# A change to a kernel

A Trainium2 kernel in Tile for eight cores. Each change is traced through the code before it is run; then its result is given, and at the end why.

## The inputs

From the reference program:

~~~python
D_MODEL = 1024
BATCH = 1
SEQ = 1024
DEPTH = 1
CHUNK = 64
EPS = 1e-6
D_MIX = D_MODEL
SB_HEADS = 8
SB_HEAD_DIM = 64
SB_WIDTH = SB_HEADS * SB_HEAD_DIM
SB_QBLOCK = 128
GDN_HEADS = 4
GDN_HEAD_DIM = 128
GDN_WIDTH = GDN_HEADS * GDN_HEAD_DIM
CONV_WIDTH = 4
SB_QKV_COLS = 3 * SB_WIDTH
GDN_QKV_COLS = 3 * GDN_WIDTH
GDN_GATE_COLS = GDN_WIDTH
IN_COLS = SB_QKV_COLS + GDN_QKV_COLS + GDN_GATE_COLS + 2 * GDN_HEADS
PEER_HEADS = 8
N_KEYS = 128
N_EXPERTS = N_KEYS * N_KEYS
PEER_TOPK = 16
PEER_QDIM = 256
PEER_HALF = PEER_QDIM // 2
PEER_TOKEN_BLOCK = 128
kernel_name = "hybrid_sbattn_gdn_peer_layer"
_drawn_inputs = setup_float32
def setup_float32(seed: int = 0) -> dict:
    key = jax.random.key(0)
    ks = jax.random.split(key, 18)
    f32 = jnp.float32
    nrm = lambda k, shape, sc: jax.random.normal(k, shape, f32) * sc
    dt = jnp.exp(jax.random.uniform(ks[8], (DEPTH, GDN_HEADS), f32, np.log(1e-3), np.log(1e-1)))
    return {
        "x": jax.random.normal(ks[0], (BATCH, SEQ, D_MODEL), f32),
        "norm1_w": 1.0 + nrm(ks[1], (DEPTH, D_MODEL), 0.02),
        "w_in": nrm(ks[2], (DEPTH, D_MODEL, IN_COLS), D_MODEL ** -0.5),
        "sb_q_norm_w": 1.0 + nrm(ks[3], (DEPTH, SB_HEAD_DIM), 0.02),
        "sb_k_norm_w": 1.0 + nrm(ks[4], (DEPTH, SB_HEAD_DIM), 0.02),
        "sb_out_norm_w": 1.0 + nrm(ks[5], (DEPTH, SB_WIDTH), 0.02),
        "gdn_conv_w": nrm(ks[6], (DEPTH, CONV_WIDTH, GDN_QKV_COLS), CONV_WIDTH ** -0.5),
        "gdn_a_log": jnp.log(jax.random.uniform(ks[7], (DEPTH, GDN_HEADS), f32, 1.0, 16.0)),
        "gdn_dt_bias": dt + jnp.log(-jnp.expm1(-dt)),
        "gdn_out_norm_w": 1.0 + nrm(ks[9], (DEPTH, GDN_HEAD_DIM), 0.02),
        "w_out": nrm(ks[10], (DEPTH, D_MIX, D_MODEL), D_MIX ** -0.5),
        "norm2_w": 1.0 + nrm(ks[11], (DEPTH, D_MODEL), 0.02),
        "peer_w_q": nrm(ks[12], (DEPTH, D_MODEL, PEER_HEADS * PEER_QDIM), D_MODEL ** -0.5),
        "peer_sub_keys_1": nrm(ks[13], (DEPTH, PEER_HEADS, N_KEYS, PEER_HALF), PEER_HALF ** -0.5),
        "peer_sub_keys_2": nrm(ks[14], (DEPTH, PEER_HEADS, N_KEYS, PEER_HALF), PEER_HALF ** -0.5),
        "peer_u": nrm(ks[15], (DEPTH, N_EXPERTS, D_MODEL), D_MODEL ** -0.5),
        "peer_v": nrm(ks[16], (DEPTH, N_EXPERTS, D_MODEL), PEER_TOPK ** -0.5),
    }
def setup_float32(seed=0):
    import zlib
    import numpy as np
    out = dict(_drawn_inputs(seed))
    spreads = {}
    factors = {'sb_q_norm_w': 5.4,
     'sb_k_norm_w': 6.286,
     'sb_out_norm_w': 10.346,
     'gdn_out_norm_w': 15.937,
     'norm2_w': 13.164}
    for name, (base, spread) in spreads.items():
        noise = np.random.default_rng([zlib.crc32(name.encode()), seed]).standard_normal(out[name].shape)
        drawn = base * np.exp(spread * noise) if base else spread * noise
        out[name] = __import__('jax').numpy.asarray(drawn.astype(out[name].dtype))
    for name, factor in factors.items():
        out[name] = (out[name] * factor).astype(out[name].dtype)
    return out
def setup_inputs():
    return {k: jnp.asarray(v).astype(jnp.bfloat16) for k, v in setup_float32(0).items()}
~~~

## The kernel

This version passes the check below. Parts that the changes do not touch are left out, as marked.

~~~python
from contextlib import ExitStack
import ml_dtypes
import numpy as np
import concourse.bass as bass
from concourse import mybir
from concourse.kernels.custom_comms.mesh import (
    tile_mesh_allgather_device,
    tile_mesh_alltoall_device,
    tile_mesh_reducescatter_device,
)
F32 = mybir.dt.float32
F16 = mybir.dt.float16
BF = mybir.dt.bfloat16
U32 = mybir.dt.uint32
AF = mybir.ActivationFunctionType
ALU = mybir.AluOpType
AX = mybir.AxisListType
EPS = 1e-6
GROUPS = [list(range(8))]
DBG = None
def input_shard_spec():
    all8 = ("core_a", "core_b", "hbm")
    return {
        "peer_u": (None, all8, None),
        "peer_v": (None, all8, None),
        "gdn_a_log": (None, ("core_a", "core_b")),
        "gdn_dt_bias": (None, ("core_a", "core_b")),
    }
def _consts():
    i = np.arange(128)
    p, f = i[:, None], i[None, :]
    c16 = [np.eye(128)]
# ... lines 33 to 55 stand in the diff
def bc_last(ap, n):
    return ap.unsqueeze(2).to_broadcast([ap.shape[0], ap.shape[1], n])
def kernel(tc, ins, outs):
    nc = tc.nc
    PE, ACT, DVE, POOL, SP = nc.tensor, nc.scalar, nc.vector, nc.gpsimd, nc.sync
    out = outs[0][0]
    pid = nc.partition_id()
    x = ins["x"][0]
    w_in = ins["w_in"][0]
    PS = bass.MemoryType.PSUM
    es = ExitStack()
    base = es.enter_context(tc.tile_pool(name="base", bufs=1))
    c16n, cbfn, c32n = _consts()
    c16 = base.tile([128, c16n.shape[1]], F16, name="c16")
    cbf = base.tile([128, cbfn.shape[1]], BF, name="cbf")
# ... lines 71 to 80 stand in the diff
    DVE.memset(lnq[:], float(np.log(128.0**-0.5)))
    one = base.tile([128, 1], F32, name="one")
    DVE.memset(one[:], 1.0)
    mhalf = base.tile([128, 16], F32, name="mhalf")
    DVE.memset(mhalf[:], -0.5)
    wfull = base.tile([128, 8, 128], F32, name="wfull")
    xown = base.tile([128, 1024], BF, name="xown")
    osend = base.tile([128, 8, 128], F32, name="osend")
    n2w = base.tile([128, 1024], BF, name="n2w")
    pid2 = pid // 2
    wv = w_in.rearrange("(k p) c -> p k c", p=128)
    right0 = ExitStack()
    UTp = right0.enter_context(tc.tile_pool(name="utp", bufs=1, side="right", reuse_waits="tile"))
    UT = UTp.tile([128, 8, 2048], BF, name="UT")
    right = ExitStack()
    A = right.enter_context(tc.tile_pool(name="ra", bufs=1, side="right"))
    pa = ExitStack()
    G = pa.enter_context(tc.tile_pool(name="g", bufs=1))
    US = pa.enter_context(tc.tile_pool(name="us", bufs=4))
    W16 = A.tile([128, 8, 520], F16, name="W16")
    wraw = W16[:].bitcast(BF)
    wg16 = A.tile([128, 8, 512], F16, name="wg16")
    wgraw = wg16[:].bitcast(BF)
# ... lines 104 to 140 stand in the diff
    PO = ps1.enter_context(tc.tile_pool(name="po", bufs=1, space=PS))
    def pjt(*shape):
        t = PJ.tile([128, 512], F32, name="pj")
        if len(shape) == 2:
            return t[:, 0 : shape[0] * shape[1]].rearrange("p (a b) -> p a b", a=shape[0])
        return t[:, 0 : shape[0]] if shape else t[:]
    ss1 = base.tile([128, 1], F32, name="ss1")
    rs1 = base.tile([128, 1], F32, name="rs1")
    xn = A.tile([128, 1024], F16, name="xn")
    hTo = A.tile([128, 8, 128], F16, name="hTo")
    hA = A.tile([128, 8, 8, 128], F16, name="hA")
    man = ExitStack()
    man.enter_context(tc.manual_schedule(engines={mybir.EngineType.Activation}))
    ACT.activation(osend[:].rearrange("p a b -> p (a b)"), xown[:], AF.Square, scale=1.0 / 32, accum_out=ss1[:])
    POOL.tensor_scalar(rs1[:], ss1[:], EPS, None, op0=ALU.add)
    POOL.tensor_tensor(rs1[:], rs1[:], mhalf[:, 0:1], op=ALU.pow)
    DVE.tensor_scalar(xn[:], xown[:], rs1[:, 0:1], None, op0=ALU.mult)
    pt = PT.tile([128, 8, 128], F16, name="pt")
    for k in range(8):
        PE.transpose(pt[:, k, :], xn[:, k * 128 : (k + 1) * 128], id16)
    DVE.tensor_copy(hTo[:], pt[:])
    tile_mesh_allgather_device(
        tc,
        hA[:].rearrange("p r k t -> p r (k t)"),
        hTo[:].rearrange("p k t -> p (k t)"),
# ... lines 166 to 176 stand in the diff
        for k in range(8):
            PE.transpose(ptu[:, k, :], ur[:, k * 128 : k * 128 + 128], idbf)
# ... lines 179 to 226 stand in the diff
        pj = pjt(4, 128)
        for b in range(4):
            for k in range(8):
                PE.matmul(pj[:, b, 0:72], hA[:, hf * 4 + b, k, :], W16[:, k, 448:520], start=k == 0, stop=k == 7)
        DVE.tensor_copy(ab[:, hf * 4 : hf * 4 + 4, :], pj[:, :, 64:72])
        DVE.tensor_copy(vnat[:, hf * 4 : hf * 4 + 4, :], pj[:, :, 0:64])
    W4 = pa.enter_context(tc.tile_pool(name="w4", bufs=1))
    g = G.tile([128, 8], F32, name="gg")
    beta = G.tile([128, 8], F32, name="beta")
    ya = G.tile([128, 8], F32, name="ya")
    t1 = G.tile([128, 8], F32, name="t1")
    t2 = G.tile([128, 8], F32, name="t2")
    nA = G.tile([128, 1], F32, name="nA")
    bcol = G.tile([128, 8], F32, name="bcol")
    ACT.preload_act_table_set("natural_log_exp_and_others")
    ACT.activation(nA[:], adtf[:, 0:1], AF.Exp)
    DVE.tensor_scalar(ya[:].unsqueeze(2), ab[:, :, bass.ds(pid2, 1)], adtf[:, 1:2], None, op0=ALU.add)
    DVE.tensor_copy(bcol[:].unsqueeze(2), ab[:, :, bass.ds(pid2 + 4, 1)])
    ACT.activation(t1[:], ya[:], AF.Abs)
    ACT.activation(t1[:], t1[:], AF.Exp, scale=-1.0)
    ACT.activation(t1[:], t1[:], AF.Ln, bias=one[:])
    DVE.tensor_scalar(t2[:], ya[:], 0.0, None, op0=ALU.max)
    DVE.tensor_tensor(t1[:], t1[:], t2[:], op=ALU.add)
    DVE.tensor_scalar(g[:], t1[:], nA[:, 0:1], -1.0, op0=ALU.mult, op1=ALU.mult)
    ACT.activation(bcol[:], bcol[:], AF.Exp, scale=-1.0)
    DVE.tensor_scalar(bcol[:], bcol[:], 1.0, None, op0=ALU.add)
    DVE.reciprocal(beta[:], bcol[:])
    GT = W4.tile([128, 8, 128], F32, name="GT", tag="gt")
    DVE.tensor_tensor(GT[:], bc_mid(tri32, 8), bc_last(g[:], 128), op=ALU.mult)
# ... lines 256 to 262 stand in the diff
    PE.matmul(pgc, tri32, g[:], start=True, stop=True)
    DVE.tensor_copy(Gc[:], pgc)
    expG = G.tile([128, 8], F32, name="expG")
    egl = G.tile([128, 8], F32, name="egl")
    eGL = G.tile([128, 8], F32, name="eGL")
    ACT.activation(expG[:], Gc[:], AF.Exp)
    ACT.activation(egl[:], Gbc[:, :, 127], AF.Exp)
    DVE.tensor_tensor(eGL[:], Gbc[:, :, 127], Gc[:], op=ALU.subtract)
    ACT.activation(eGL[:], eGL[:], AF.Exp)
    d1 = W4.tile([128, 8, 128], F32, name="d1", tag="gt")
# ... lines 273 to 280 stand in the diff
    POOL.tensor_tensor(E[:], E[:], bc_last(beta[:], 128), op=ALU.mult)
    def proj(c0, c1, hf):
        m = c1 - c0
        pj = pjt()
        for k in range(8):
            PE.matmul(pj[0:m, :], W16[:, k, c0:c1], hA[:, hf * 4 : hf * 4 + 4, k, :], start=k == 0, stop=k == 7)
# ... lines 287 to 350 stand in the diff
        h4 = slice(hf * 4, hf * 4 + 4)
        pkk = pjt(4, 128)
        for c in range(4):
            cs = slice((hf * 4 + c) * 128, (hf * 4 + c) * 128 + 128)
            PE.matmul(pkk[:, c, :], gq[:, 1, cs], gq[:, 1, cs], start=True, stop=True)
        DVE.tensor_tensor(AA[:, h4, :], pkk[:], E[:, h4, :], op=ALU.mult)
        pkq = pjt(4, 128)
        for c in range(4):
            cs = slice((hf * 4 + c) * 128, (hf * 4 + c) * 128 + 128)
            PE.matmul(pkq[:, c, :], gq[:, 1, cs], gq[:, 0, cs], start=True, stop=True)
        DVE.tensor_tensor(iT[:, h4, :], pkq[:], ET[:, h4, :], op=ALU.mult)
    rw = G.tile([128, 8, 192], F16, name="rw")
    kd = G.tile([128, 8, 128], F16, name="kd")
    bg = G.tile([128, 8], F32, name="bg")
# ... lines 365 to 370 left out
    ptv = PT.tile([128, 8, 64], F16, name="pt")
    for c in range(8):
        PE.transpose(ptv[:, c, :], vs[:, c * 128 : c * 128 + 128], id16[0:64, 0:64])
    DVE.tensor_tensor(rw[:, :, 0:64], ptv[:], bc_last(beta[:], 64), op=ALU.mult)
    SB = pa.enter_context(tc.tile_pool(name="sb", bufs=2))
    def sb_a(i):
        L = 128 * (i + 1)
        s = SB.tile([128, 1025], F32, name="s")
        POOL.memset(s[:, L : L + 1], 1.0)
        for c0 in range(0, L, 512):
            n = min(512, L - c0)
            pz = pjt()
            PE.matmul(pz[:, 0:n], qT[:, 0, i * 128 : i * 128 + 128], qT[:, 1, c0 : c0 + n], start=True, stop=True)
            ACT.activation(s[:, c0 : c0 + n], pz[:, 0:n], AF.Sigmoid, scale=-0.125)
# ... lines 385 to 391 stand in the diff
        ptw = PT.tile([128, 8, 128], F16, name="pt")
        for kb in range(i + 1):
            PE.transpose(ptw[:, kb, :], w[:, kb * 128 : kb * 128 + 128], id16)
        wT = SB.tile([128, 8, 128], F16, name="wT")
        DVE.tensor_copy(wT[:, 0 : i + 1, :], ptw[:, 0 : i + 1, :])
        po = pjt()
        for kb in range(i + 1):
            PE.matmul(po[:, 0:64], wT[:, kb, :], vnat[:, kb, :], start=kb == 0, stop=kb == i)
        DVE.tensor_copy(osend[:, i, 0:64], po[:, 0:64])
    TU = pa.enter_context(tc.tile_pool(name="tu", bufs=2))
# ... lines 402 to 408 stand in the diff
            def uu(c):
                return id16 if l == 0 else Um[hf][:, c, :]
            def tt_(c):
                return id16 if l == 0 else Tm[hf][:, c, :]
            p1 = pjt(4, 128)
            for c in range(4):
                PE.matmul(p1[:, c, :], AA[:, hf * 4 + c, :], uu(c), start=True, stop=True)
            P1 = TU.tile([128, 4, 128], F16, name=f"P1{hf}")
            DVE.tensor_tensor(P1[:], p1, bc_mid(lmask[l], 4), op=ALU.mult)
            pu = pjt(4, 128)
            for c in range(4):
                PE.matmul(pu[:, c, :], id16, uu(c), start=True, stop=False)
                PE.matmul(pu[:, c, :], tt_(c), P1[:, c, :], start=False, stop=True)
            nU = TU.tile([128, 4, 128], F16, name=f"nU{hf}")
            ACT.copy(nU[:], pu)
            if l < 6:
                pt_ = pjt(4, 128)
                for c in range(4):
                    PE.matmul(pt_[:, c, :], P1[:, c, :], tt_(c), start=True, stop=True)
                nT = TU.tile([128, 4, 128], F16, name=f"nT{hf}")
                DVE.tensor_tensor(nT[:], pt_, bc_mid(id16, 4) if l == 0 else Tm[hf][:], op=ALU.add)
                Tm[hf] = nT
# ... lines 431 to 440 stand in the diff
        for c in range(2):
            cc = c2 * 2 + c
            PE.matmul(pw[:, c, :], Um[cc // 4][:, cc % 4, :], rw[:, cc, :], start=True, stop=True)
        ACT.copy(uw[:, c2 * 2 : c2 * 2 + 2, :], pw)
    MT = G.tile([128, 8, 128], F16, name="MT")
    RT = G.tile([128, 8, 128], F16, name="RT")
    for hf in range(2):
        pm = pjt(4, 128)
# ... lines 449 to 457 stand in the diff
            PE.matmul(pr[:, c, :], uw[:, cc, 64:192], iT[:, cc, :], start=True, stop=True)
        DVE.tensor_tensor(RT[:, hf * 4 : hf * 4 + 4, :], qdT[:, hf * 4 : hf * 4 + 4, :], pr[:], op=ALU.subtract)
    S16 = G.tile([128, 8, 64], F16, name="S16")
    pS = PO.tile([128, 8, 64], F32, name="pS")
    for c in range(7):
        PE.matmul(pS[:, c, :], kd[:, c, :], uw[:, c, 0:64], start=c == 0, stop=False, skip_group_check=True)
    for c in range(7):
        if c > 0:
            PE.matmul(pS[:, c, :], MT[:, c, :], S16[:, c - 1, :], start=False, stop=c == 6, skip_group_check=True)
        DVE.tensor_copy(S16[:, c, :], pS[:, c, :])
    pgo = pjt(8, 64)
    for c in range(8):
        PE.matmul(pgo[:, c, :], iT[:, c, :], uw[:, c, 0:64], start=True, stop=c == 0)
# ... lines 471 to 477 stand in the diff
    wqp = right.enter_context(tc.tile_pool(name="wqp", bufs=1, side="right", reuse_waits="tile"))
    wq = wqp.tile([128, 8, 2048], BF, name="wq")
    keysT = wqp.tile([128, 16, 128], BF, name="keysT")
    wout = wqp.tile([128, 8, 1024], BF, name="wout")
    wov = ins["w_out"][0]
    wqv = ins["peer_w_q"][0].rearrange("(k p) c -> p k c", p=128)
    SP.dma_start(out=wout[0:64, :, :], in_=wov[0:512, :].rearrange("(r p) d -> p r d", p=64))
    SP.dma_start(out=wout[64:128, :, :], in_=wov[512:1024, :].rearrange("(r p) d -> p r d", p=64))
    for k in range(0, 8, 2):
        SP.dma_start(out=wq[:, k : k + 2, :], in_=wqv[:, k : k + 2, :])
    for hh, nm in enumerate(["peer_sub_keys_1", "peer_sub_keys_2"]):
        kr = US.tile([128, 8, 128], BF, name="kraw", tag="ur")
        SP.dma_start(out=kr[:], in_=ins[nm][0].rearrange("h k d -> k h d"))
        ptu = PT.tile([128, 8, 128], BF, name="pt")
        for h in range(8):
            PE.transpose(ptu[:, h, :], kr[:, h, :], idbf)
        ACT.copy(keysT[:].rearrange("p (h u) k -> p h u k", u=2)[:, :, hh, :], ptu[:])
    nsq = base.tile([128, 8, 64], F32, name="nsq")
    nss = base.tile([128, 8], F32, name="nss")
    DVE.tensor_tensor(nsq[:], osend[:, :, 0:64], osend[:, :, 0:64], op=ALU.mult)
    DVE.tensor_reduce(nss[:], nsq[:], axis=AX.X, op=ALU.add)
    POOL.tensor_scalar(nss[:], nss[:], 1.0 / 64, EPS, op0=ALU.mult, op1=ALU.add)
    POOL.tensor_tensor(nss[:], nss[:], mhalf[:, 0:8], op=ALU.pow)
    DVE.tensor_tensor(osend[:, :, 0:64], osend[:, :, 0:64], bc_last(nss[:], 64), op=ALU.mult)
    ps1.close()
    mixr = base.tile([128, 8, 128], F32, name="mixr")
    tile_mesh_alltoall_device(tc, mixr[:], osend[:], replica_groups=GROUPS)
    pa.close()
# ... lines 506 to 512 stand in the diff
    x2 = DP.tile([128, 1024], F32, name="x2")
    PU = es.enter_context(tc.tile_pool(name="pu", bufs=3, space=PS))
    ps3 = ExitStack()
    P3 = ps3.enter_context(tc.tile_pool(name="p3", bufs=2, space=PS))
    P3c = ps3.enter_context(tc.tile_pool(name="p3c", bufs=2, space=PS))
    P3b = ps3.enter_context(tc.tile_pool(name="p3b", bufs=1, space=PS))
    msq = DP.tile([128, 8, 64], F32, name="msq")
    mss = DP.tile([128, 8], F32, name="mss")
    gss = DP.tile([128, 8], F32, name="gss")
    mix = DP.tile([128, 8, 128], F16, name="mix")
    DVE.tensor_tensor(msq[:], mixr[:, :, 64:128], mixr[:, :, 64:128], op=ALU.mult)
    DVE.tensor_reduce(mss[:], msq[:], axis=AX.X, op=ALU.add)
    DVE.tensor_tensor(
        gss[:].rearrange("p (a b) -> p a b", b=2),
        mss[:, 0::2].unsqueeze(2).to_broadcast([128, 4, 2]),
        mss[:, 1::2].unsqueeze(2).to_broadcast([128, 4, 2]),
        op=ALU.add,
# ... lines 530 to 559 left out
    tile_mesh_allgather_device(
# ... lines 561 to 564 left out
        replica_groups=GROUPS,
# ... lines 566 to 571 left out
    for hf in range(2):
# ... lines 573 to 578 left out
    for c4 in range(4):
        pq = P3.tile([128, 4, 128], F32, name="px")
        for c in range(4):
            cc = c4 * 4 + c
# ... lines 583 to 586 left out
    for c4 in range(4):
        psc = P3c.tile([128, 4, 128], F32, name="psc")
        for c in range(4):
            PE.matmul(psc[:, c, :], qq[:, c4 * 4 + c, :], keysT[:, c4 * 4 + c, :], start=True, stop=True)
        pscs.append(psc)
    v16 = DP.tile([128, 16, 16], F32, name="v16")
    i16 = DP.tile([128, 16, 16], U32, name="i16")
    TK = D.enter_context(tc.tile_pool(name="tk", bufs=2))
    for hh in range(16):
        rep = TK.tile([128, 128], F32, name="rep")
        DVE.max(v16[:, hh, 0:8], pscs[hh // 4][:, hh % 4, :])
        DVE.match_replace(rep[:], v16[:, hh, 0:8], pscs[hh // 4][:, hh % 4, :], -3e38)
        DVE.max(v16[:, hh, 8:16], rep[:])
        DVE.max_index(i16[:, hh, 0:8], v16[:, hh, 0:8], pscs[hh // 4][:, hh % 4, :])
        DVE.max_index(i16[:, hh, 8:16], v16[:, hh, 8:16], rep[:])
# ... lines 602 to 649 stand in the diff
    DVE.tensor_copy(geT[:], pge[:])
    D.close()
    ps3.close()
    right.close()
    R2 = right0.enter_context(tc.tile_pool(name="r2", bufs=1, side="right", reuse_waits="tile"))
    V = R2.tile([128, 16, 1024], BF, name="V")
    vv = ins["peer_v"][0].rearrange("(e p) d -> p e d", p=128)
    for e in range(0, 16, 4):
        SP.dma_start(out=V[:, e : e + 4, :], in_=vv[:, e : e + 4, :])
    Gs = [R2.tile([128, 8, 16, 64], BF, name="Gs0")]
    Gr = [None, None]
    F = es.enter_context(tc.tile_pool(name="f", bufs=2, reuse_waits="tile"))
    PGG = es.enter_context(tc.tile_pool(name="pgb", bufs=2, space=PS))
# ... lines 663 to 681 stand in the diff
            Gs[0][:].rearrange("q s k t -> q s (k t)"),
            replica_groups=GROUPS,
        )
        for e in range(16):
            pu = PU.tile([128, 8, 64], F32, name="pu")
            for k in range(8):
                PE.matmul(
                    pu[:], UT[:, k, e * 128 : e * 128 + 128], hnA[:, :, k, p * 64 : p * 64 + 64], start=k == 0, stop=k == 7
                )
            ACT.activation(act[:, e, p], pu[:], AF.Gelu_apprx_tanh)
        for e in range(16):
            DVE.tensor_tensor(act[:, e, p], act[:, e, p], Gr[p][:, :, e, :], op=ALU.mult)
    for p in range(2):
        for m2 in range(2):
# ... lines 696 to 713 left out
            tile_mesh_reducescatter_device(
# ... lines 715 to 718 left out
                replica_groups=GROUPS,
# ... lines 720 to 732 left out
~~~

## The check

Each version is built for the chip and then run in the instruction-level simulator with its race detector on. The run must end, and the outputs must be finite and agree with the reference within bounds. A version can fail by a data race, a semaphore race, a deadlock, NaN or inf, wrong values, a read of memory that it has not written, or a refusal by the build. The simulator fills memory that was never written with NaN and refuses most reads of bytes that still belong to an earlier tile. Tile gives a tile its slot at its first write; tiles of one tag take their slots in the order in which the code first writes them, while other ready work may be reordered; a deadlock over slots is found when the kernel is built.

## Change 1, to the kernel above

~~~diff
--- before.py
+++ after.py
@@ -33,23 +33,10 @@
     for l in range(7):
         up = ((f >> l) == (p >> l) + 1) & ((f >> (l + 1)) == (p >> (l + 1)))
         c16.append(-up.astype(np.float32))
-    m = np.zeros((128, 1024))
-    m[:, 896:] = f >= p
-    c16.append(m)
+    c16.append(f >= p)
     c16 = np.concatenate(c16, axis=1).astype(np.float16)
-    cbf = np.concatenate([np.eye(128), np.ones((128, 128)), np.broadcast_to(f, (128, 128))], axis=1)
-    cbf = cbf.astype(ml_dtypes.bfloat16)
-    c32 = np.concatenate(
-        [
-            np.eye(128),
-            np.ones((128, 128)),
-            (p <= f).astype(np.float32),
-            np.where(f < p, 0.0, -1e30),
-            np.where(f >= p, 0.0, -1e30),
-            np.broadcast_to(np.arange(16)[None, :], (128, 16)),
-        ],
-        axis=1,
-    ).astype(np.float32)
+    cbf = np.concatenate([np.eye(128), np.broadcast_to(f, (128, 128))], axis=1).astype(ml_dtypes.bfloat16)
+    c32 = np.concatenate([np.eye(128), (p <= f).astype(np.float32)], axis=1).astype(np.float32)
     return c16, cbf, c32
 def bc_mid(ap, n):
     return ap.unsqueeze(1).to_broadcast([ap.shape[0], n, ap.shape[1]])
@@ -71,10 +58,23 @@
     c32 = base.tile([128, c32n.shape[1]], F32, name="c32")
     id16 = c16[:, 0:128]
     lmask = [c16[:, 128 + 128 * l : 256 + 128 * l] for l in range(7)]
-    sbmask = c16[:, 1024:2048]
-    idbf, onesbf, iotabf = cbf[:, 0:128], cbf[:, 128:256], cbf[:, 256:384]
-    id32, ones32, tri32 = c32[:, 0:128], c32[:, 128:256], c32[:, 256:384]
-    negl, negu, iota16 = c32[:, 384:512], c32[:, 512:640], c32[:, 640:656]
+    sbmask = base.tile([128, 1024], F16, name="sbmask")
+    POOL.memset(sbmask[:, 0:896], 0.0)
+    POOL.tensor_copy(sbmask[:, 896:1024], c16[:, 1024:1152])
+    idbf, iotabf = cbf[:, 0:128], cbf[:, 128:256]
+    id32, tri32 = c32[:, 0:128], c32[:, 128:256]
+    ones32 = base.tile([128, 128], F32, name="ones32")
+    POOL.memset(ones32[:], 1.0)
+    onesbf = base.tile([128, 128], BF, name="onesbf")
+    POOL.memset(onesbf[:], 1.0)
+    bdones = base.tile([128, 128], BF, name="bdones")
+    POOL.memset(bdones[:], 0.0)
+    POOL.memset(bdones[0:64, 0:64], 1.0)
+    POOL.memset(bdones[64:128, 64:128], 1.0)
+    negl = base.tile([128, 128], F32, name="negl")
+    negu = base.tile([128, 128], F32, name="negu")
+    POOL.tensor_scalar(negl[:], tri32, -1e30, None, op0=ALU.mult)
+    POOL.tensor_scalar(negu[:], tri32, 1e30, -1e30, op0=ALU.mult, op1=ALU.add)
     epst = base.tile([128, 1], F32, name="epst")
     DVE.memset(epst[:], EPS)
     lnq = base.tile([128, 1], F32, name="lnq")
@@ -104,37 +104,41 @@
     n1 = base.tile([128, 8], F32, name="n1")
     n1b = base.tile([128, 8], BF, name="n1b")
     adt = base.tile([128, 2], BF, name="adt")
-    sbqk = base.tile([64, 2], BF, name="sbqk")
+    sbqk = base.tile([128, 1], BF, name="sbqk")
     convw = base.tile([128, 3, 4], BF, name="convw")
     gow = base.tile([128, 128], BF, name="gow")
     sbow = A.tile([128, 512], BF, name="sbow")
     SP.dma_start(out=xown[:], in_=x[bass.ds(pid * 128, 128), :])
-    ACT.dma_start(out=c16[:], in_=nc.inline_tensor(c16n, name="c16n")[:, :])
-    ACT.dma_start(out=n1b[:], in_=ins["norm1_w"][0].rearrange("(k p) -> p k", p=128))
-    ACT.dma_start(out=cbf[:], in_=nc.inline_tensor(cbfn, name="cbfn")[:, :])
-    SP.dma_start(out=wraw[:, :, 512:520], in_=wv[:, :, 3584:3592])
+    SP.dma_start(out=c16[:, 0:128], in_=nc.inline_tensor(c16n[:, 0:128], name="c16a")[:, :])
+    SP.dma_start(out=n1b[:], in_=ins["norm1_w"][0].rearrange("(k p) -> p k", p=128))
     for o, n, off in [
         (448, 64, pid * 64 + 1024),
+        (512, 8, 3584),
+        (320, 128, pid2 * 128 + 2048),
+        (192, 128, pid2 * 128 + 1536),
         (0, 64, pid * 64),
-        (64, 64, pid * 64 + 2560),
-        (192, 128, pid2 * 128 + 1536),
-        (320, 128, pid2 * 128 + 2048),
-        (128, 64, pid * 64 + 512),
+        (64, 64, pid * 64 + 512),
+        (128, 64, pid * 64 + 2560),
     ]:
         SP.dma_start(out=wraw[:, :, o : o + n], in_=wv[:, :, bass.ds(off, n)])
-    SP.dma_start(out=wgraw[:, :, :], in_=wv[:, :, 3072:3584])
-    ACT.dma_start(out=c32[:], in_=nc.inline_tensor(c32n, name="c32n")[:, :])
-    ACT.dma_start(out=adt[:, 0:1], in_=ins["gdn_a_log"][0:1, 0:1].partition_broadcast(128))
-    ACT.dma_start(out=adt[:, 1:2], in_=ins["gdn_dt_bias"][0:1, 0:1].partition_broadcast(128))
+    SP.dma_start(out=cbf[:], in_=nc.inline_tensor(cbfn, name="cbfn")[:, :])
+    uv = ins["peer_u"][0].rearrange("(e p) d -> p e d", p=128)
+    urs = {}
+    def u_load(e):
+        urs[e] = US.tile([128, 1024], BF, name="ur", tag="ur")
+        SP.dma_start(out=urs[e][:], in_=uv[:, e, :])
+    SP.dma_start(out=c32[:], in_=nc.inline_tensor(c32n, name="c32n")[:, :])
+    SP.dma_start(out=adt[:, 0:1], in_=ins["gdn_a_log"][0:1, 0:1].partition_broadcast(128))
+    SP.dma_start(out=adt[:, 1:2], in_=ins["gdn_dt_bias"][0:1, 0:1].partition_broadcast(128))
     cw = ins["gdn_conv_w"][0]
-    ACT.dma_start(out=convw[:, 0, :], in_=cw[:, bass.ds(pid2 * 128, 128)].rearrange("j c -> c j"))
-    ACT.dma_start(out=convw[:, 1, :], in_=cw[:, bass.ds(pid2 * 128 + 512, 128)].rearrange("j c -> c j"))
-    ACT.dma_start(out=convw[64:128, 2, :], in_=cw[:, bass.ds(pid * 64 + 1024, 64)].rearrange("j c -> c j"))
-    ACT.dma_start(out=sbqk[:, 0:1], in_=ins["sb_q_norm_w"][0].unsqueeze(1))
-    ACT.dma_start(out=sbqk[:, 1:2], in_=ins["sb_k_norm_w"][0].unsqueeze(1))
-    ACT.dma_start(out=gow[:], in_=ins["gdn_out_norm_w"][0:1, :].partition_broadcast(128))
-    ACT.dma_start(out=sbow[:], in_=ins["sb_out_norm_w"][0:1, :].partition_broadcast(128))
-    ACT.dma_start(out=n2w[:], in_=ins["norm2_w"][0:1, :].partition_broadcast(128))
+    SP.dma_start(out=convw[:, 1, :], in_=cw[:, bass.ds(pid2 * 128 + 512, 128)].rearrange("j c -> c j"))
+    SP.dma_start(out=convw[:, 0, :], in_=cw[:, bass.ds(pid2 * 128, 128)].rearrange("j c -> c j"))
+    SP.dma_start(out=convw[0:64, 2, :], in_=cw[:, bass.ds(pid * 64 + 1024, 64)].rearrange("j c -> c j"))
+    for e in range(4):
+        u_load(e)
+    SP.dma_start(out=c16[:, 128:], in_=nc.inline_tensor(c16n[:, 128:].copy(), name="c16b")[:, :])
+    SP.dma_start(out=sbqk[0:64, 0:1], in_=ins["sb_q_norm_w"][0].unsqueeze(1))
+    SP.dma_start(out=sbqk[64:128, 0:1], in_=ins["sb_k_norm_w"][0].unsqueeze(1))
     ps1 = ExitStack()
     PT = ps1.enter_context(tc.tile_pool(name="pt", bufs=2, space=PS))
     PJ = ps1.enter_context(tc.tile_pool(name="pj", bufs=5, space=PS))
@@ -166,11 +170,6 @@
         "R p f -> S p R f",
         replica_groups=GROUPS,
     )
-    uv = ins["peer_u"][0].rearrange("(e p) d -> p e d", p=128)
-    urs = {}
-    def u_load(e):
-        urs[e] = US.tile([128, 1024], BF, name="ur", tag="ur")
-        SP.dma_start(out=urs[e][:], in_=uv[:, e, :])
     def u_block(e):
         ur = urs.pop(e)
         ptu = PT.tile([128, 8, 128], BF, name="pt")
@@ -179,48 +178,34 @@
         ACT.copy(UT[:, :, e * 128 : e * 128 + 128], ptu[:])
         if e + 4 < 16:
             u_load(e + 4)
-    for e in range(4):
-        u_load(e)
     DVE.tensor_copy(n1[:], n1b[:])
+    for c0, c1 in [(448, 520), (320, 448), (192, 320), (0, 192)]:
+        for k in range(8):
+            DVE.tensor_scalar(W16[:, k, c0:c1], wraw[:, k, c0:c1], n1[:, k : k + 1], None, op0=ALU.mult)
     adtf = base.tile([128, 2], F32, name="adtf")
     DVE.tensor_copy(adtf[:], adt[:])
-    for k in range(8):
-        DVE.tensor_scalar(W16[:, k, :], wraw[:, k, :], n1[:, k : k + 1], None, op0=ALU.mult)
-    for k in range(8):
-        DVE.tensor_scalar(wg16[:, k, :], wgraw[:, k, :], n1[:, k : k + 1], None, op0=ALU.mult)
-    sbqkf = base.tile([64, 2], F32, name="sbqkf")
-    DVE.tensor_copy(sbqkf[:], sbqk[:])
     convf = base.tile([128, 3, 4], F32, name="convf")
     DVE.tensor_copy(convf[:, 0:2, :], convw[:, 0:2, :])
-    DVE.tensor_copy(convf[64:128, 2, :], convw[64:128, 2, :])
+    DVE.tensor_copy(convf[0:64, 2, :], convw[0:64, 2, :])
     dgs = []
     for w_ in range(3):
         dg = A.tile([128, 4, 128], BF, name=f"dg{w_}")
-        r0 = 64 if w_ == 2 else 0
+        m = 64 if w_ == 2 else 128
         for j in range(4):
-            DVE.tensor_scalar(dg[r0:128, j, :], idbf[r0:128, :], convf[r0:128, w_, j : j + 1], None, op0=ALU.mult)
+            DVE.tensor_scalar(dg[0:m, j, :], idbf[0:m, :], convf[0:m, w_, j : j + 1], None, op0=ALU.mult)
         dgs.append(dg)
-    for e in range(3):
+    sbqkf = base.tile([128, 1], F32, name="sbqkf")
+    DVE.tensor_copy(sbqkf[:], sbqk[:])
+    for e in range(8):
         u_block(e)
-    pg = pjt()
-    for k in range(8):
-        PE.matmul(pg, hTo[:, k, :], wg16[:, k, :], start=k == 0, stop=k == 7)
-    sg = A.tile([128, 512], F32, name="sg")
-    ACT.activation(sg[:], pg, AF.Silu)
-    POOL.tensor_tensor(
-        wfull[:, :, 64:128].rearrange("p (h r) d -> p h r d", r=2),
-        sg[:].rearrange("p (h r d) -> p h r d", h=4, r=2),
-        gow[:].rearrange("p (r d) -> p r d", r=2).unsqueeze(1).to_broadcast([128, 4, 2, 64]),
-        op=ALU.mult,
-    )
-    POOL.tensor_copy(wfull[:, :, 0:64], sbow[:].rearrange("p (r d) -> p r d", r=8))
-    for e in range(3, 6):
-        u_block(e)
-    qkraw = A.tile([64, 2, 1024], F32, name="qkraw")
+    SP.dma_start(out=wgraw[:, :, :], in_=wv[:, :, 3072:3584])
+    SP.dma_start(out=gow[:], in_=ins["gdn_out_norm_w"][0:1, :].partition_broadcast(128))
+    SP.dma_start(out=sbow[:], in_=ins["sb_out_norm_w"][0:1, :].partition_broadcast(128))
+    SP.dma_start(out=n2w[:], in_=ins["norm2_w"][0:1, :].partition_broadcast(128))
+    qkraw = A.tile([128, 1024], F32, name="qkraw")
     raws = [A.tile([128, 1027], F16, name=f"raw{i}") for i in range(3)]
     for i in range(3):
-        r0 = 64 if i == 2 else 0
-        POOL.memset(raws[i][r0:128, 0:3], 0.0)
+        POOL.memset(raws[i][:, 0:3], 0.0)
     vnat = G.tile([128, 8, 64], F16, name="vnat")
     ab = G.tile([128, 8, 8], F32, name="ab")
     for hf in range(2):
@@ -256,7 +241,7 @@
     Gbc = W4.tile([128, 8, 128], F32, name="Gbc")
     for hf in range(2):
         pgg = pjt(4, 128)
-        PE.matmul(pgg, ones32, GT[:, hf * 4 : hf * 4 + 4, :], start=True, stop=True)
+        PE.matmul(pgg, ones32[:], GT[:, hf * 4 : hf * 4 + 4, :], start=True, stop=True)
         ACT.copy(Gbc[:, hf * 4 : hf * 4 + 4, :], pgg)
     Gc = G.tile([128, 8], F32, name="Gc")
     pgc = pjt(8)
@@ -273,8 +258,8 @@
     E = W4.tile([128, 8, 128], F32, name="E")
     ET = d1
     POOL.tensor_tensor(d1[:], bc_last(Gc[:], 128), Gbc[:], op=ALU.subtract)
-    DVE.tensor_tensor(E[:], d1[:], bc_mid(negl, 8), op=ALU.add)
-    POOL.tensor_tensor(ET[:], bc_mid(negu, 8), d1[:], op=ALU.subtract)
+    DVE.tensor_tensor(E[:], d1[:], bc_mid(negl[:], 8), op=ALU.add)
+    POOL.tensor_tensor(ET[:], bc_mid(negu[:], 8), d1[:], op=ALU.subtract)
     ACT.activation(E[:], E[:], AF.Exp)
     ACT.activation(ET[:], ET[:], AF.Exp)
     ACT.activation(Gbc[:], Gbc[:], AF.Exp)
@@ -287,64 +272,88 @@
         return pj
     def hs_(hf):
         return slice(hf * 512, hf * 512 + 512)
-    for hf in range(2):
-        pj = proj(0, 128, hf)
-        DVE.tensor_copy(raws[2][64:128, 3 + hf * 512 : 515 + hf * 512], pj[64:128, :])
-        ACT.copy(qkraw[:, 0, hs_(hf)], pj[0:64, :])
-    for hf in range(2):
-        DVE.tensor_copy(raws[1][:, 3 + hf * 512 : 515 + hf * 512], proj(320, 448, hf))
-    for hf in range(2):
-        DVE.tensor_copy(raws[0][:, 3 + hf * 512 : 515 + hf * 512], proj(192, 320, hf))
+    def rsl(hf):
+        return slice(3 + hf * 512, 515 + hf * 512)
+    N = pa.enter_context(tc.tile_pool(name="n", bufs=2))
     qs = W4.tile([128, 1024], F32, name="qs")
     ks = W4.tile([128, 1024], F32, name="ks")
     vs = G.tile([64, 1024], F16, name="vs")
     qT = G.tile([64, 2, 1024], F16, name="qT")
     gq = G.tile([128, 2, 1024], F16, name="gq")
-    for i, dst in [(2, vs), (1, ks), (0, qs)]:
+    sqs = {}
+    def conv(i, hf):
+        m = 64 if i == 2 else 128
+        pj = pjt()
+        for j in range(4):
+            PE.matmul(
+                pj[0:m, :],
+                dgs[i][0:m, j, 0:m],
+                raws[i][0:m, hf * 512 + j : hf * 512 + j + 512],
+                start=j == 0,
+                stop=j == 3,
+            )
+        return pj
+    def conv_silu(i, dst):
         for hf in range(2):
-            r0, m = (64, 64) if i == 2 else (0, 128)
-            pj = pjt()
-            for j in range(4):
-                PE.matmul(
-                    pj[0:m, :],
-                    dgs[i][r0:128, j, r0:128],
-                    raws[i][r0:128, hf * 512 + j : hf * 512 + j + 512],
-                    start=j == 0,
-                    stop=j == 3,
-                )
-            ACT.activation(dst[:, hs_(hf)], pj[0:m, :], AF.Silu)
-    for hf in range(2):
-        pj = proj(128, 192, hf)
-        DVE.tensor_copy(qkraw[:, 1, hs_(hf)], pj[0:64, :])
+            ACT.activation(dst[:, hs_(hf)], conv(i, hf), AF.Silu)
+            sqs[i, hf] = N.tile([128, 512], BF, name="sqq", tag="sqq", bufs=4)
+            DVE.tensor_tensor(sqs[i, hf][:], dst[:, hs_(hf)], dst[:, hs_(hf)], op=ALU.mult)
+    def rnorm(sq, ones, bias, scale):
+        pj = pjt()
+        PE.matmul(pj, ones[:], sq[:], start=True, stop=True)
+        rr = N.tile([128, 512], F32, name="rr", tag="rr")
+        ACT.activation(rr[:], pj, AF.Ln, bias=epst[:], scale=scale)
+        ACT.activation(rr[:], rr[:], AF.Exp, scale=-0.5, bias=bias)
+        return rr
+    for hf in range(2):
+        ACT.copy(raws[1][:, rsl(hf)], proj(320, 448, hf))
+    for hf in range(2):
+        ACT.copy(raws[0][:, rsl(hf)], proj(192, 320, hf))
+    conv_silu(1, ks)
+    conv_silu(0, qs)
+    for k in range(8):
+        DVE.tensor_scalar(wg16[:, k, :], wgraw[:, k, :], n1[:, k : k + 1], None, op0=ALU.mult)
+    pg = pjt()
+    for k in range(8):
+        PE.matmul(pg, hTo[:, k, :], wg16[:, k, :], start=k == 0, stop=k == 7)
+    sg = A.tile([128, 512], F32, name="sg")
+    ACT.activation(sg[:], pg, AF.Silu)
     ACT.preload_act_table_set("natural_log_exp_and_others")
-    N = pa.enter_context(tc.tile_pool(name="n", bufs=2))
-    for i, src in [(1, ks), (0, qs)]:
-        for hf in range(2):
-            sqq = N.tile([128, 512], BF, name="sqq2", tag="sqq")
-            POOL.tensor_tensor(sqq[:], src[:, hs_(hf)], src[:, hs_(hf)], op=ALU.mult)
-            pj = pjt()
-            PE.matmul(pj, onesbf, sqq[:], start=True, stop=True)
-            rr = N.tile([128, 512], F32, name="rr2", tag="rr")
-            ACT.activation(rr[:], pj, AF.Ln, bias=epst[:])
-            if i == 0:
-                ACT.activation(rr[:], rr[:], AF.Exp, scale=-0.5, bias=lnq[:])
-            else:
-                ACT.activation(rr[:], rr[:], AF.Exp, scale=-0.5)
-            DVE.tensor_tensor(gq[:, i, hs_(hf)], src[:, hs_(hf)], rr[:], op=ALU.mult)
-    for i in range(2):
-        for hf in range(2):
-            sqq = N.tile([64, 512], BF, name="sqq", tag="sqq")
-            DVE.tensor_tensor(sqq[:], qkraw[:, i, hs_(hf)], qkraw[:, i, hs_(hf)], op=ALU.mult)
-            pj = pjt()
-            PE.matmul(pj[0:64, :], onesbf[0:64, 0:64], sqq[:], start=True, stop=True)
-            rr = N.tile([64, 512], F32, name="rr", tag="rr")
-            ACT.activation(rr[:], pj[0:64, :], AF.Ln, bias=epst[0:64], scale=1.0 / 64)
-            ACT.activation(rr[:], rr[:], AF.Exp, scale=-0.5)
+    for hf in range(2):
+        rr = rnorm(sqs[1, hf], onesbf, 0.0, 1.0)
+        DVE.tensor_tensor(gq[:, 1, hs_(hf)], ks[:, hs_(hf)], rr[:], op=ALU.mult)
+    for hf in range(2):
+        DVE.tensor_copy(qkraw[:, hs_(hf)], proj(0, 128, hf))
+    for hf in range(2):
+        rr = rnorm(sqs[0, hf], onesbf, lnq[:], 1.0)
+        DVE.tensor_tensor(gq[:, 0, hs_(hf)], qs[:, hs_(hf)], rr[:], op=ALU.mult)
+    for hf in range(2):
+        ACT.copy(raws[2][0:64, rsl(hf)], proj(128, 192, hf)[0:64, :])
+    for hf in range(2):
+        sqq = N.tile([128, 512], BF, name="sqq", tag="sqq", bufs=4)
+        DVE.tensor_tensor(sqq[:], qkraw[:, hs_(hf)], qkraw[:, hs_(hf)], op=ALU.mult)
+        rr = rnorm(sqq, bdones, 0.0, 1.0 / 64)
+        for i in range(2):
+            ps_ = slice(i * 64, i * 64 + 64)
             DVE.scalar_tensor_tensor(
-                qT[:, i, hs_(hf)], qkraw[:, i, hs_(hf)], sbqkf[:, i : i + 1], rr[:], op0=ALU.mult, op1=ALU.mult
+                qT[:, i, hs_(hf)], qkraw[ps_, hs_(hf)], sbqkf[ps_, 0:1], rr[ps_, :], op0=ALU.mult, op1=ALU.mult
             )
+    for hf in range(2):
+        pj = conv(2, hf)
+        sv = N.tile([64, 512], F32, name="sv", tag="rr")
+        ACT.activation(sv[:], pj[0:64, :], AF.Sigmoid)
+        DVE.tensor_tensor(vs[:, hs_(hf)], pj[0:64, :], sv[:], op=ALU.mult)
+    POOL.tensor_tensor(
+        wfull[:, :, 64:128].rearrange("p (h r) d -> p h r d", r=2),
+        sg[:].rearrange("p (h r d) -> p h r d", h=4, r=2),
+        gow[:].rearrange("p (r d) -> p r d", r=2).unsqueeze(1).to_broadcast([128, 4, 2, 64]),
+        op=ALU.mult,
+    )
+    POOL.tensor_copy(wfull[:, :, 0:64], sbow[:].rearrange("p (r d) -> p r d", r=8))
     qdT = G.tile([128, 8, 128], F16, name="qdT")
     POOL.tensor_tensor(qdT[:], gq[:, 0, :].rearrange("p (c i) -> p c i", c=8), Gbc[:], op=ALU.mult)
+    IE = G.tile([128, 8, 128], F16, name="IE")
+    POOL.tensor_tensor(IE[:], bc_mid(id32, 8), bc_last(egl[:], 128), op=ALU.mult)
     AA = G.tile([128, 8, 128], F16, name="AA")
     iT = G.tile([128, 8, 128], F16, name="iT")
     for hf in range(2):
@@ -385,7 +394,7 @@
         DVE.tensor_tensor_scan(
             s[:, 0:L][:, ::-1], s[:, 0:L][:, ::-1], sbmask[:, 1024 - L : 1024][:, ::-1], 1.0, op0=ALU.mult, op1=ALU.max
         )
-        w = SB.tile([128, 1024], F16, name="w")
+        w = SB.tile([128, 1024], F16, name="w", bufs=3)
         POOL.tensor_tensor(w[:, 0:L], s[:, 1 : L + 1], s[:, 0:L], op=ALU.subtract)
         return w
     def sb_b(i, w):
@@ -402,7 +411,6 @@
     Tm = [None, None]
     Um = [None, None]
     sbw = {0: sb_a(0)}
-    sb_b(0, sbw[0])
     for l in range(7):
         for hf in range(2):
             h4 = slice(hf * 4, hf * 4 + 4)
@@ -431,10 +439,9 @@
             Um[hf] = nU
         sbw[l + 1] = sb_a(l + 1)
         if l:
-            sb_b(l, sbw[l])
-        if l < 5:
-            u_block(6 + 2 * l)
-            u_block(7 + 2 * l)
+            sb_b(l - 1, sbw[l - 1])
+        if l in (0, 2, 4, 6):
+            u_block(8 + l // 2)
     uw = G.tile([128, 8, 192], F16, name="uw")
     for c2 in range(4):
         pw = pjt(2, 192)
@@ -449,9 +456,7 @@
         for c in range(4):
             cc = hf * 4 + c
             PE.matmul(pm[:, c, :], uw[:, cc, 64:192], kd[:, cc, :], start=True, stop=True)
-        for c in range(4):
-            cc = hf * 4 + c
-            DVE.scalar_tensor_tensor(MT[:, cc, :], id32, egl[:, cc : cc + 1], pm[:, c, :], op0=ALU.mult, op1=ALU.subtract)
+        DVE.tensor_tensor(MT[:, hf * 4 : hf * 4 + 4, :], IE[:, hf * 4 : hf * 4 + 4, :], pm, op=ALU.subtract)
         pr = pjt(4, 128)
         for c in range(4):
             cc = hf * 4 + c
@@ -471,7 +476,10 @@
         if c > 0:
             PE.matmul(pgo[:, c, :], RT[:, c, :], S16[:, c - 1, :], start=False, stop=True)
     DVE.tensor_copy(osend[:, :, 64:128], pgo)
-    sb_b(7, sbw[7])
+    for i in range(6, 8):
+        sb_b(i, sbw[i])
+    for e in range(12, 16):
+        u_block(e)
     man.close()
     right.close()
     right = ExitStack()
@@ -506,7 +514,7 @@
     C = es.enter_context(tc.tile_pool(name="c", bufs=1, reuse_waits="tile"))
     act = C.tile([128, 16, 2, 8, 64], BF, name="act")
     hnA = C.tile([128, 8, 8, 128], F16, name="hnA")
-    geT = C.tile([128, 3, 128], F32, name="geT")
+    geT = C.tile([128, 3, 128], BF, name="geT")
     x2s = C.tile([128, 2, 4, 128], F32, name="x2s")
     D = ExitStack()
     DP = D.enter_context(tc.tile_pool(name="d", bufs=1, reuse_waits="tile"))
@@ -602,48 +610,63 @@
     i16f = DP.tile([128, 8, 2, 16], BF, name="i16f")
     DVE.tensor_copy(i16f[:].rearrange("p h u i -> p (h u) i"), i16[:])
     vh = v16[:].rearrange("p (h u) i -> p h u i", u=2)
-    cand = DP.tile([128, 8, 256], F32, name="cand")
-    for h in range(8):
+    cand = DP.tile([128, 8, 64], F32, name="cand")
+    for i0, ni, nj, o in [(0, 1, 16, 0), (1, 1, 8, 16), (2, 2, 8, 24), (4, 4, 4, 40), (8, 8, 1, 56)]:
         DVE.tensor_tensor(
-            cand[:, h, :].rearrange("p (i j) -> p i j", i=16),
-            bc_last(vh[:, h, 0, :], 16),
-            bc_mid(vh[:, h, 1, :], 16),
+            cand[:, :, o : o + ni * nj].rearrange("p h (i j) -> p h i j", i=ni),
+            vh[:, :, 0, i0 : i0 + ni].unsqueeze(3).to_broadcast([128, 8, ni, nj]),
+            vh[:, :, 1, 0:nj].unsqueeze(2).to_broadcast([128, 8, ni, nj]),
             op=ALU.add,
         )
     bst = DP.tile([128, 8, 16], F32, name="bst")
     cix = DP.tile([128, 8, 16], U32, name="cix")
     for h in range(8):
-        rep = TK.tile([128, 256], F32, name="rep2")
+        rep = TK.tile([128, 64], F32, name="rep2")
         DVE.max(bst[:, h, 0:8], cand[:, h, :])
         DVE.match_replace(rep[:], bst[:, h, 0:8], cand[:, h, :], -3e38)
         DVE.max(bst[:, h, 8:16], rep[:])
         DVE.max_index(cix[:, h, 0:8], bst[:, h, 0:8], cand[:, h, :])
         DVE.max_index(cix[:, h, 8:16], bst[:, h, 8:16], rep[:])
     ge = DP.tile([128, 3, 8, 16], F32, name="ge")
+    gz = DP.tile([128, 8], F32, name="gz")
     DVE.tensor_tensor(ge[:, 2], bst[:], bc_last(bst[:, :, 0], 16), op=ALU.subtract)
     ACT.activation(ge[:, 2], ge[:, 2], AF.Exp)
-    gz = DP.tile([128, 8], F32, name="gz")
-    DVE.tensor_reduce(gz[:], ge[:, 2], axis=AX.X, op=ALU.add)
-    DVE.reciprocal(gz[:], gz[:])
-    DVE.tensor_tensor(ge[:, 2], ge[:, 2], bc_last(gz[:], 16), op=ALU.mult)
-    cpt = DP.tile([128, 2, 8, 16], U32, name="cpt")
-    DVE.tensor_scalar(cpt[:, 0], cix[:], 4, None, op0=ALU.logical_shift_right)
-    DVE.tensor_scalar(cpt[:, 1], cix[:], 15, None, op0=ALU.bitwise_and)
+    cx = cix[:].rearrange("p h r -> p (h r)")
+    cu = DP.tile([128, 4, 128], U32, name="cu")
+    cf = DP.tile([128, 3, 128], F32, name="cf")
+    cp = DP.tile([128, 2, 128], BF, name="cp")
+    DVE.tensor_scalar(cu[:, 0], cx, 3, None, op0=ALU.logical_shift_right)
+    DVE.tensor_scalar(cu[:, 1], cx, 2, None, op0=ALU.logical_shift_right)
+    DVE.tensor_scalar(cu[:, 2], cx, 7, None, op0=ALU.bitwise_and)
+    DVE.tensor_scalar(cu[:, 3], cx, 3, None, op0=ALU.bitwise_and)
+    DVE.tensor_copy(cf[:, 2], cx)
+    DVE.tensor_scalar(cf[:, 0], cu[:, 0], -1.0, 0.0, op0=ALU.add, op1=ALU.max)
+    DVE.tensor_scalar(cf[:, 1], cu[:, 1], -6.0, None, op0=ALU.add)
+    DVE.tensor_tensor(cf[:, 0], cf[:, 0], cf[:, 1], op=ALU.max)
+    DVE.scalar_tensor_tensor(cp[:, 0], cf[:, 2], -48.0, cf[:, 0], op0=ALU.add, op1=ALU.max)
+    DVE.tensor_scalar(cf[:, 0], cf[:, 2], 56.0, None, op0=ALU.is_lt)
+    DVE.tensor_tensor(cf[:, 0], cf[:, 0], cu[:, 3], op=ALU.mult)
+    DVE.tensor_tensor(cf[:, 1], cu[:, 2], cu[:, 3], op=ALU.subtract)
+    DVE.scalar_tensor_tensor(cf[:, 1], cf[:, 2], 40.0, cf[:, 1], op0=ALU.is_lt, op1=ALU.mult)
+    DVE.tensor_tensor(cf[:, 0], cf[:, 0], cf[:, 1], op=ALU.add)
+    DVE.tensor_tensor(cf[:, 1], cf[:, 2], cu[:, 2], op=ALU.subtract)
+    DVE.scalar_tensor_tensor(cf[:, 1], cf[:, 2], 16.0, cf[:, 1], op0=ALU.is_lt, op1=ALU.mult)
+    DVE.tensor_tensor(cp[:, 1], cf[:, 0], cf[:, 1], op=ALU.add)
     for u in range(2):
         eq = TK.tile([128, 128, 16], BF, name="eq")
-        DVE.tensor_tensor(
-            eq[:],
-            bc_last(cpt[:, u].rearrange("p h r -> p (h r)"), 16),
-            bc_mid(iota16, 128),
-            op=ALU.is_equal,
-        )
+        DVE.tensor_tensor(eq[:], bc_last(cp[:, u], 16), bc_mid(iotabf[:, 0:16], 128), op=ALU.is_equal)
         DVE.tensor_tensor(
             eq[:].rearrange("p (h r) i -> p h r i", h=8),
             eq[:].rearrange("p (h r) i -> p h r i", h=8),
             i16f[:, :, u, :].unsqueeze(2).to_broadcast([128, 8, 16, 16]),
             op=ALU.mult,
         )
-        DVE.tensor_reduce(ge[:, u].rearrange("p h r -> p (h r)"), eq[:], axis=AX.X, op=ALU.add)
+        for n in (8, 4, 2):
+            DVE.tensor_tensor(eq[:, :, 0:n], eq[:, :, 0:n], eq[:, :, n : 2 * n], op=ALU.add)
+        DVE.tensor_tensor(ge[:, u].rearrange("p h r -> p (h r)"), eq[:, :, 0], eq[:, :, 1], op=ALU.add)
+    DVE.tensor_reduce(gz[:], ge[:, 2], axis=AX.X, op=ALU.add)
+    DVE.reciprocal(gz[:], gz[:])
+    DVE.tensor_tensor(ge[:, 2], ge[:, 2], bc_last(gz[:], 16), op=ALU.mult)
     pge = P3b.tile([128, 3, 128], F32, name="pge", tag="pm")
     for u in range(3):
         PE.transpose(pge[:, u, :], ge[:, u].rearrange("p h r -> p (h r)"), id32)
@@ -663,19 +686,19 @@
     PV = es.enter_context(tc.tile_pool(name="pv", bufs=3, space=PS))
     for p in range(2):
         Gr[p] = R2.tile([128, 8, 16, 64], BF, name="Gr", tag="Gr")
-        for t4 in range(16):
-            O1 = F.tile([128, 4, 128], BF, name="O1")
-            O2 = F.tile([128, 4, 128], BF, name="O2")
-            pgb = PGG.tile([128, 4, 128], F32, name="pgb")
-            for t in range(4):
-                tt = p * 64 + t4 * 4 + t
-                DVE.tensor_scalar(O1[:, t, :], iotabf, geT[:, 0, tt : tt + 1], geT[:, 2, tt : tt + 1], op0=ALU.is_equal, op1=ALU.mult)
-                DVE.tensor_scalar(O2[:, t, :], iotabf, geT[:, 1, tt : tt + 1], None, op0=ALU.is_equal)
-                PE.matmul(pgb[:, t, :], O2[:, t, :], O1[:, t, :], start=True, stop=True)
-            ACT.copy(
-                Gs[0][:, :, :, t4 * 4 : t4 * 4 + 4],
-                pgb[:].rearrange("q t (s k) -> q s k t", s=8),
-            )
+        for t8 in range(8):
+            O = F.tile([128, 2, 8, 128], BF, name="O")
+            O1 = F.tile([128, 8, 128], BF, name="O1")
+            ts = slice(p * 64 + t8 * 8, p * 64 + t8 * 8 + 8)
+            for u in range(2):
+                DVE.tensor_tensor(O[:, u], bc_mid(iotabf, 8), bc_last(geT[:, u, ts], 128), op=ALU.is_equal)
+            POOL.tensor_tensor(O1[:], O[:, 0], bc_last(geT[:, 2, ts], 128), op=ALU.mult)
+            for t2 in range(2):
+                pgb = PGG.tile([128, 4, 128], F32, name="pgb")
+                for t in range(4):
+                    PE.matmul(pgb[:, t, :], O[:, 1, t2 * 4 + t, :], O1[:, t2 * 4 + t, :], start=True, stop=True)
+                t0 = t8 * 8 + t2 * 4
+                ACT.copy(Gs[0][:, :, :, t0 : t0 + 4], pgb[:].rearrange("q t (s k) -> q s k t", s=8))
         tile_mesh_alltoall_device(
             tc,
             Gr[p][:].rearrange("q r k t -> q r (k t)"),
~~~

### Trace

1. The diff, in order.
- Constants: `c16` becomes 128 + 7·128 + 128 = 1152 columns, `cbf` 256, `c32` 256.
- Setup: `sbmask`, `ones32`, `onesbf`, `bdones`, `negl` and `negu` become `base` tiles that POOL fills, partly from `c16` and `c32`.
- Loads: all move to SP, `c16` is split at column 128, and `sbqk` becomes [128, 1].
- `u_load` moves up. Eight `u_block` calls run early and the rest later.
- `W16` is scaled in column ranges. The v convolution moves to partitions 0:64, with q and k together at 0:128.
- New `conv_silu` and `rnorm`: tag `sqq` has 4 bufs, tag `rr` has 2.
- `IE` feeds `MT`. `w` gets 3 bufs and `sb_b` is delayed.
- `geT` becomes BF. Candidates shrink to 64 per head with a new decode. One-hots are built 8 tokens at a time, with a POOL multiply.

2. Constant slices. `lmask[6]` covers 128 + 768 = 896 to 1024, and the triangle sits at 1024:1152. `idbf` is 0:128 and `iotabf` is 128:256. `id32` is 0:128 and `tri32` is 128:256. All slices match the new arrays. The old `sbmask` was zeros for 896 columns and then `f >= p`, so the new tile has the intended layout if its source holds data.

3. Who writes that source? The setup lines read:
`POOL.tensor_copy(sbmask[:, 896:1024], c16[:, 1024:1152])`
`POOL.tensor_scalar(negl[:], tri32, -1e30, None, op0=ALU.mult)`
`POOL.tensor_scalar(negu[:], tri32, 1e30, -1e30, op0=ALU.mult, op1=ALU.add)`
They stand after `c32 = base.tile(...)`, ahead of `epst`. The writers are `SP.dma_start(out=c32[:], ...)` and `SP.dma_start(out=c16[:, 128:], ...)`, both in the later load hunk, after `W16`, `wg16`, `n1` and `sbow` are declared.

4. Could an earlier line fill `c16` or `c32`? The text from `c16n, cbfn, c32n = _consts()` through `c16 = base.tile`, `cbf = base.tile`, `c32 = base.tile` and the slices is printed with no DMA in it. The following lines are memsets of `epst`, `lnq`, `one` and `mhalf`, tile declarations and pools. In the previous version `id16`, `sbmask` and `tri32` were views only, so nothing read the bytes before the loads. That ordering was harmless then. Now three instructions read there.

5. Could the scheduler move the reads after the loads? Dependencies come from access history in the order of the code. At the copy the history of `c16` has no write, so no read-after-write edge can be made. The later DMA instead becomes a write after a read and must wait for the POOL reads. Other ready work may be reordered, but this edge fixes the wrong order. `c16` columns 1024:1152 and `c32` columns 128:256 therefore have no data when read, on every schedule. The tile also has no slot until its first write, which comes later still.

6. Consequence if execution continued: `sbmask[:, 896:1024]` feeds the scan in every `sb_a`, and `negl`/`negu` feed `E` and `ET`. The bytes would be the simulator's NaN fill, so NaN would follow. The read of unwritten memory comes earlier than any NaN in an output.

7. Remaining places: the moved projections. `W16` 0:128 is q and k, 128:192 v, 192:320 GDN q, 320:448 GDN k, 448:520 the stick-breaking v and gates. The load offsets `pid * 64 + 512` at 64 and `pid * 64 + 2560` at 128 agree. `raws[2]`, `convw` and `dgs[2]` all use partitions 0:64. For i = 1, `qkraw`, `sbqkf` and `rr` all start at partition 64, so the two SBUF tensor inputs share a quadrant, as the Trainium skill's VectorE page asks. This closes.

8. Tags. `sqs` takes four `sqq` slots: (1,0), (1,1), (0,0), (0,1). The next two `sqq` writes come after all four `rnorm` matmuls in the code, so slots are free. `rr` has two slots, each consumed by a DVE multiply before the third use. `sv` takes the same tag after the `qT` writes. For `w`, at l = 1 the live set is w0, w1, w2; at l = 2 `sb_a(3)` reuses w0 after `sb_b(0)`; at l = 6 w5, w6, w7 are live. Three bufs fit.

9. U blocks. The early loop runs 0 to 7, l in (0, 2, 4, 6) gives 8 to 11, and the tail gives 12 to 15. Four loads are issued first and each block loads e + 4 below 16, so all sixteen are loaded once. `kraw` on tag `ur` comes afterwards. No cycle appears here.

10. Candidate decode. Segments start at 0, 16, 24, 40, 56 and end at 64. Index 16: row max(1, -2) = 1, column (16 & 3) + (0 - 0) = 0. Index 39: row max(3, 3) = 3, column 3 + (7 - 3) = 7. Index 55: row max(5, 7, 7) = 7, column 3. Index 63: row 15, column 0. Index 15: row 0, column 3 + 4 + 8 = 15. Pair (i, j) can be among the top 16 only if (i+1)(j+1) ≤ 16, and each segment is wide enough for that. This closes.

11. One-hots. POOL's multiply reads `O` and `geT`, both in SBUF, and GpSimd touches no PSUM there. Indices up to 127 are exact in bf16. Each `pgb` gets four 128-column matmuls, one 2 KiB bank. `IE` and `pm` give DVE one PSUM input. Nothing fails here.

12. Weighing: one fault is certain and early, since POOL reads `c16[:, 1024:1152]` and `tri32` ahead of the only DMAs that write them. NaN would be its after-effect; a build-time complaint about a tile read before its first write is a lesser possibility. The forecast is a read of memory that was never written.

Verdict before the run: it reads memory that it has not written, or goes out of bounds (chance of passing: 4 in 100).

### Result

The version was refused by the build.

~~~text
ValueError: Not enough space for pool "tu" with 12 kb per partition, max_allocated=0 in MemoryType.SB. There was 10.40625 kb per partition left
Pool allocated at kernel.py:455
~~~

## Trying a fix

The message says pool `tu` needs 12 kb with 10.40625 kb left. Its six [128, 4, 128] F16 tags take 1 kb each, twice. The shortage is 1632 bytes. Constant tiles add 448 bytes, `IE` 2048, `sqq` with four bufs 2048 and `w` with three 2048; the smaller `qkraw` returns 4096. The net 2496 bytes consume the former margin. The repair must free 2 kb without shortening a needed lifetime: each half of `IE` is last read by the subtraction that writes `MT`, with equal shape and dtype, so `MT` can be `IE`. Cutting `w` or `sqq` would reorder the pipelined work. Trace steps 3 to 5 also hold: POOL reads `c16` and `tri32` before their loads, so those three instructions move below them.

~~~diff
--- before.py
+++ after.py
@@ -61,5 +61,4 @@
     sbmask = base.tile([128, 1024], F16, name="sbmask")
     POOL.memset(sbmask[:, 0:896], 0.0)
-    POOL.tensor_copy(sbmask[:, 896:1024], c16[:, 1024:1152])
     idbf, iotabf = cbf[:, 0:128], cbf[:, 128:256]
     id32, tri32 = c32[:, 0:128], c32[:, 128:256]
@@ -74,6 +73,4 @@
     negl = base.tile([128, 128], F32, name="negl")
     negu = base.tile([128, 128], F32, name="negu")
-    POOL.tensor_scalar(negl[:], tri32, -1e30, None, op0=ALU.mult)
-    POOL.tensor_scalar(negu[:], tri32, 1e30, -1e30, op0=ALU.mult, op1=ALU.add)
     epst = base.tile([128, 1], F32, name="epst")
     DVE.memset(epst[:], EPS)
@@ -197,4 +194,7 @@
     sbqkf = base.tile([128, 1], F32, name="sbqkf")
     DVE.tensor_copy(sbqkf[:], sbqk[:])
+    POOL.tensor_copy(sbmask[:, 896:1024], c16[:, 1024:1152])
+    POOL.tensor_scalar(negl[:], tri32, -1e30, None, op0=ALU.mult)
+    POOL.tensor_scalar(negu[:], tri32, 1e30, -1e30, op0=ALU.mult, op1=ALU.add)
     for e in range(8):
         u_block(e)
@@ -450,5 +450,5 @@
             PE.matmul(pw[:, c, :], Um[cc // 4][:, cc % 4, :], rw[:, cc, :], start=True, stop=True)
         ACT.copy(uw[:, c2 * 2 : c2 * 2 + 2, :], pw)
-    MT = G.tile([128, 8, 128], F16, name="MT")
+    MT = IE
     RT = G.tile([128, 8, 128], F16, name="RT")
     for hf in range(2):
~~~

Removing one `G` tile leaves 12.40625 kb for the 12 kb pool. The later `wqp` pool needs 53248 bytes, and the closed `A` pool gave back about 53472, so it should fit. The subtraction runs in place over identical addresses. The moved POOL reads now follow both loads and precede every use of the masks. Remaining risk lies in the larger `F` pool beside left-out tiles and in numerical or scheduling faults the refusal hid. Chance of passing: 77 in 100.

The patched version passed the check.

The pass confirms that the build places `tu` and the later pools; the patched version was not run on a chip. Writing `MT` over `IE` cures the space fault and keeps both deeper buffers. It gives up `IE` as a value that can be read after the subtraction. No run tested the mask move alone, so its need rests on the code. `RT` could be written over `qdT` the same way, should more room be needed.

## Why change 1 failed

Each open SBUF pool holds, for each tag, its `bufs` times the largest tile, and all open pools share one space per partition, left and right together. A pool can therefore be refused for bytes added elsewhere: the edit leaves `TU` as it was. Before the change a small margin protected it, about 864 bytes if padding is ignored.

On a chip. The build refuses this version, so no program exists and nothing reaches a chip.

The trace in hindsight. No step visited the space total. Step 8 counted slots for `sqq` and `w` and concluded "Three bufs fit", which settles rotation, not bytes. Step 1 listed the added tiles without pricing them.

The printed shapes bring the total near the limit. At `tu`, approximately: `base` 27,000 bytes (with `nsq` and `mixr`, which it declares further down), `UT` 32,768, `A` 53,400, `G` 33,400 (with `MT` and `RT`, also declared later), `US` 8,192, `W4` 20,480, `N` 8,192, `SB` 18,500. That is about 202,000 of the 212,992 bytes that the Trainium skill's SBUF page gives as usable (about 208 KiB). About 11,000 remain for 12,288. The small distance from the build's own figure is partly rounding and padding.

Steps 3 to 5 hold: POOL reads `c16[:, 1024:1152]` and `tri32` before the DMAs that write them. No run had the misordering without the space fault, so its own failure was not seen. Step 12 ranked it first, although pool allocation refused the build before anything could run.

To carry over. When a change adds buffers or tiles to a kernel whose pools nearly fill SBUF, add up the bytes per partition at each pool opened late, counting tiles that a still-open pool declares further down.
